# Two-layer residual trunk: window mixing, stick-breaking attention, squared-ReLU MLPs

A Trainium2 kernel in Tile, and a series of changes to it. Each change is traced through the code, then its result is given.

The kernel runs 512 tokens through two layers: a windowed mixing block, an MLP, an attention block over eight head pairs, and a second MLP, with RMS norms around each. Matrix operands are split into a high and a low F32R part, and TensorE accumulates their products into `ps` tiles, eight PSUM slots of one bank each; ScalarE and VectorE read the banks back into SBUF. Weights are queued by `want` in the order of use and prepared by `make`, and `place` puts them into three `w` slots and one `wx` slot, every fourth counted attention weight going to `wx`. Attention follows the entries of `ATT_ORDER`: `P` projects keys and queries, `S` scores and weighs, `T` transposes, `A` multiplies by values, `O` projects out; `end()` follows `END_ORDER` with five engines in manual order. Tile derives the semaphores from the accesses, and a slot passes to the next tile of its tag once every access of its holder is done.

## The inputs

The reference program's inputs, by name, type and shape:

~~~text
x: float32 [1, 512, 1024]
pool_w: float32 [1, 4, 256, 256]
pool_scale: float32 [1, 1024]
w_q: float32 [1, 1024, 1024]
w_kv: float32 [1024, 2048]
kv_norm_g: float32 [1024]
w_o: float32 [1, 1024, 1024]
w_up: float32 [2, 1024, 4096]
w_down: float32 [2, 4096, 1024]
mix_pre_g: float32 [2, 1024]
mix_post_g: float32 [2, 1024]
mlp_pre_g: float32 [2, 1024]
mlp_post_g: float32 [2, 1024]
~~~

## The kernel

This version passes the check below. Parts that the changes do not touch are left out, as marked.

~~~python
from contextlib import ExitStack, nullcontext
from functools import partial
import numpy as np
import concourse.bass as bass
import concourse.tile as tile
from concourse import mybir
from concourse._compat import with_exitstack
F32 = mybir.dt.float32
F32R = mybir.dt.float32r
ACT = mybir.ActivationFunctionType
ALU = mybir.AluOpType
P = 128
D = 1024
S = 512
T = S // P
KC = D // P
FF = 4096
NJ = FF // P
GRP = 4
GROUPS = (2, 3, 3, 3, 3)
MOST = max(GROUPS)
HEADS = 16
HD = 64
PAIRS = HEADS // 2
WINDOWS = (2, 4, 8, 16)
EPS = 1e-6
TINY = 1e-24
TS = [slice(t * P, (t + 1) * P) for t in range(T)]
NS = [slice(0, 512), slice(512, 1024)]
SEG = {3: (0, 512), 2: (512, 384), 1: (896, 256), 0: (1152, 128)}
NSEG = 1280
MIX_ORDER = [
# ... lines 33 to 36 left out
    n01 m20 s31 n10 h00 n11 i1 t01 l00 t11 s20 t10 f30 g31 m30 h10 k1 h01 h11 l01 s30 l10 s21 l11 i2 V3
    z6 u0 V2 g30 i3 a31 a21 S31 a30 S21 u1 g20 S30 a20 W3 S20 k2 n30 u2 W2 n31 n21 n20 t21 k3 t31 h21
    t30 h31 t20 l21 u3 h30 l31 h20 l30 l20""".split()
]
ATT_ORDER = [
    (w[0], int(w[1]), [int(c) for c in w[2:]])
    for w in """H001 N2 H101 N3 H023 H123 P0 S0 P1 T0 S1 A0 P2 T1 S2 A1 P3 T2 O00123 A2 S3 P4 V201 T3 A3
    S4 P5 T4 V223 S5 A4 P6 V301 T5 S6 A5 V323 P7 T6 E1""".split()
]
END_ORDER = [
    (w if w.startswith("d7") else w.rstrip("0123456789"), [int(c) for c in w if c.isdigit() and not w.startswith("d7")])
    for w in """D6 R0 R1 z01 z00 x01 z02 x00 z11 x02 z12 y02 sc0 A60 y01 y00 x11 z10 oc60 A61 y11 x10 od60 E01 y10
    mu0 oc61 x12 E00 y12 od61 sc1 T00 hh6 T02 T01 ah00 O00 ah02 d7h ah01 O01 hl6 al02 F01 mu1 E11 ov01
    T11 al00 T10 ah11 al01 F11 ah10 al11 T12 A70 al10 ah12 d7l al12 ov00 A71 oc70 od70 O10 oc71 od71 F00
    ov10 hh7 O11 hl7 G01 ov11 G00 ev01 G11 ev00 s01 E10 ev11 s00 g01 s11 F10 V0 g00 G10 a01 O20 a00 S01
    ev10 S00 O21 ov20 s10 W0 g11 O30 V1 ov21 n01 g10 n00 t01 a11 t00 h01 O31 ov30 a10 S11 E20 ov31 i1
    l01 F20 S10 k1 G20 i0 W1 E21 ev20 R3 n11 k0 s20 F21 t11 h00 g20 G21 R2 E31 h11 l00 ev21 F31 n10 l11
    s21 t10 G31 h10 g21 V2 E30 ev31 a20 s31 F30 l10 S20 G30 a21 i2 u0 ev30 S21 s30 wt2 W2 H g31 g30 vt3 n20 V3 H
    u1 n21 a31 i3 a30 k2 S31 t20 S30 t21 wt3 W3 H h20 u2 l20 n31 k3 n30 h21 t31 t30 h31 l21 u3 h30 l31 l30""".split()
]
def last_steps(text):
    return [(w[0], [int(c) for c in w[1:]]) for w in text.split()]
MLP_ORDER = [
    last_steps("""p00012 p01012 p003 v00 s00 p013 v01 s01 g00 g01 V0 p100123 v10 s10 a00 S00 a01 S01 g10 W0
# ... lines 61 to 67 left out
R_SCALE, R_MIX_POST0, R_MLP_PRE0, R_MLP_POST0, R_MIX_POST1, R_MLP_POST1 = range(6)
C_MIX_PRE0, C_KV, C_MIX_PRE1, C_MLP_PRE1 = range(4)
@with_exitstack
def trunk(ctx, tc, x, consts, grow, pw, wup, wdn, wq, wk, wv, wo, out):
    nc = tc.nc
    pool = lambda name, bufs=1, **kw: ctx.enter_context(tc.tile_pool(name=name, bufs=bufs, **kw))
    keep = pool("keep")
    work = pool("work")
    wts = pool("wts")
    psum = pool("psum", 8, space=bass.MemoryType.PSUM)
    dram = pool("dram", space=bass.MemoryType.DRAM)
    nc.scalar.preload_act_table_set("sigmoid_and_others")
    uid = [0]
    def name(s):
        uid[0] += 1
        return f"{s}{uid[0]}"
    def ps():
        return psum.tile([P, 512], F32, tag="ps", name=name("ps"))
    xt = [keep.tile([P, D], F32, tag=f"x{t}", name=f"x{t}") for t in range(T)]
    eye = keep.tile([P, P + 4 * KC], F32, tag="eye", name="eye")
    ident, gc = eye[:, :P], eye[:, P:]
    for n in NS:
        nc.sync.dma_start(xt[0][:, n], x[TS[0], n])
    mhalf = keep.tile([P, 1], F32, tag="mhalf", name="mhalf")
    nc.vector.memset(mhalf, -0.5)
    xn3 = work.tile([P, 3, D], F32, tag="xn3", name="xn3")
    turn = [0]
    def xn_tile():
        turn[0] += 1
        return xn3[:, turn[0] % 3]
    def spare_tile():
        return work.tile([P, D], F32, tag="spare", name=name("spare"))
    def gain_row(r, t=None):
        t = work.tile([P, D], F32, tag="grow", name=name("grow")) if t is None else t
        nc.sync.dma_start(t, grow[r : r + 1, :].broadcast_to((P, D)))
        return t
    behind, latest = {}, {}
    def weight(src, tiles, scaled=None, raw=None):
        if raw is None:
            raw = wts.tile([P, D], F32, tag="raw", bufs=2, name=name("raw"))
        nc.sync.dma_start(raw, src)
        def later(engine):
            return tc.issue_after(behind[engine].ins) if engine in behind else nullcontext()
        if scaled is not None:
            with later("pool"):
                scaled(raw)
        hi, lo = tiles
        with later("act"):
            nc.scalar.copy(hi, raw)
        with later("dve"):
            nc.vector.tensor_tensor(out=lo, in0=raw, in1=hi.bitcast(F32), op=ALU.subtract)
        return hi, lo
    def gains(lo, n):
        def scaled(raw):
            for k in range(n):
                c = raw[:, k * D // n : (k + 1) * D // n]
                nc.scalar.mul(c, c, gc[:, lo + k : lo + k + 1])
        return scaled
    gate, queue, made, ahead, dn_pool, att_pool, dn_raw = [False], [], {}, 4, [None], [None], {}
    def want(key, src, scaled=None):
        queue.append((key, src, scaled))
    def place(k):
        if k[0] == "dn":
            return dn_pool[0].pop(0)
        if k == ("o", 6):
            both = att_pool[0].tile([P, 2, D], F32R, tag="v", bufs=2, name=name("w"))
        else:
            count[0] += 1
            fourth = k[0] in "vkqo" and count[0] % 4 == 0 or k[0] == "up" and k[2] == 1
            both = wts.tile([P, 2, D], F32R, tag="wx" if fourth else "w", bufs=1 if fourth else 3, name=name("w"))
        return [both[:, 0], both[:, 1]]
    apart, kept, going = [], {}, []
    def split_apart(mp):
        if going and going[0] is not None and going[0][1] == 3:
            k, _, raw, hi, _ = going.pop(0)
            kept[k] = dram.tile([2, P, D], F32, tag=f"kept{len(kept)}", name=name("kept"))
            for n, t in enumerate((hi.bitcast(F32), raw)):
                latest["sp"] = nc.sync.dma_start(kept[k][n], t)
        if apart:
            k, src, scaled = apart.pop(0)
            n = len(apart) % 5
            if n < 3:
                raw = mp.tile([P, D], F32, tag="apart", bufs=3, name=name("apart"))
            else:
                raw = spare_tile() if n == 3 else work.tile([P, D], F32, tag="grow", name=name("apart"))
# ... lines 153 to 166 left out
    def make():
        k, src, scaled = queue.pop(0)
        if k in kept:
            made[k] = place(k)
            for n, t in enumerate(made[k]):
                latest["sp"] = nc.sync.dma_start(t.bitcast(F32), kept[k][n])
            return
        made[k] = weight(src, place(k), scaled, dn_raw.pop(k, None))
    def fill(n=1):
        if gate[0]:
            behind.update(latest)
        for _ in range(n):
            if queue and len(made) < ahead and (queue[0][0][0] != "dn" or dn_pool[0]):
                make()
    def get(key):
        while key not in made:
            make()
        return made.pop(key)
    for l in range(2):
        if l == 1:
            n = len(queue)
            for what, i, part in ATT_ORDER:
                if what == "H" and not i and 0 in part:
                    for h in range(4):
                        want(("v", 0, h), wv[h], gains(C_KV * KC + 2 * h, 2))
                elif what == "V" and 0 in part:
                    for h in range(2):
                        want(("v", i, h), wv[2 * i + h], gains(C_KV * KC + 4 * h, 4))
                elif what == "P":
                    want(("k", i), wk[i], gains(C_KV * KC, KC))
                    want(("q", i), wq[i], gains(C_MIX_PRE1 * KC, KC))
                elif what == "O" or what == "E":
                    for c in range(2 * i, 2 * i + 2 if what == "O" else PAIRS):
                        want(("o", c), wo[c])
            apart.extend(x for x in queue[n:] if x[0] not in [("o", c) for c in range(2)])
            queue[n - GRP : n + GRP] = queue[n : n + GRP] + queue[n - GRP : n]
        for j in range(NJ):
            want(("up", l, j), wup[l, j])
        for j in range(NJ - GRP, NJ):
            want(("dn", l, j), wdn[l, j])
    def split(src, hi, lo):
        latest["act"] = nc.scalar.copy(hi, src)
        latest["dve"] = nc.vector.tensor_tensor(out=lo, in0=src, in1=hi.bitcast(F32), op=ALU.subtract)
    def square_sum(src, junk, st, col):
        latest["act"] = nc.scalar.activation(junk, src, ACT.Square, scale=D**-0.5, accum_out=st[:, col : col + 1])
    def total(st, col, eps, op=ALU.add, engine=None):
        (engine or nc.gpsimd).tensor_scalar(
            out=st[:, col + 2 : col + 3], in0=st[:, col : col + 1], scalar1=st[:, col + 1 : col + 2],
            scalar2=eps, op0=ALU.add, op1=op,
        )
    def power(st, col):
        r = st[:, col + 3 : col + 4]
        latest["pool"] = nc.gpsimd.tensor_tensor(out=r, in0=st[:, col + 2 : col + 3], in1=mhalf, op=ALU.pow)
        return r
    def mm3(dst, ah, al, bh, bl, start, stop):
        nc.tensor.matmul(dst, ah, bh, start=start, stop=False)
        nc.tensor.matmul(dst, ah, bl, start=False, stop=False)
        nc.tensor.matmul(dst, al, bh, start=False, stop=stop)
    xnh = keep.tile([P, KC, S], F32R, tag="xnh", name="xnh")
    xnl = keep.tile([P, KC, S], F32R, tag="xnl", name="xnl")
    mlp_eps, normed_by, early = {}, {}, []
    class Update:
        def __init__(self, t, gpost, scaled, eps=EPS, gpre=None, final=False, xn=None, gcol=None):
            self.t, self.gpost, self.scaled, self.eps = t, gpost, scaled, eps
            self.gpre, self.gcol, self.final = gpre, gcol, final
            self.xn = xn_tile() if xn is None else xn
            self.st = keep.tile([P, 8], F32, tag=f"stat{t}", bufs=4, name=name("stat"))
            self.summed = False
            self.cuts = NS
            if final and t == T - 1:
                self.cuts, self.scaled = [NS[0], slice(512, 768), slice(768, 1024)], xn_tile()
        def squares_of(self, n, y):
            square_sum(y, self.xn[:, self.cuts[n]], self.st, (0, 1, 4)[n])
            if n == 1 and len(self.cuts) > 2:
                total(self.st, 0, self.eps)
        def product(self, n, y):
            cut = self.cuts[n]
            return nc.vector.tensor_tensor(out=self.scaled[:, cut], in0=y, in1=self.gpost[:, cut], op=ALU.mult)
        def first_total(self, engine=None):
            total(self.st, 0, self.eps, engine=engine)
            self.summed = True
# ... lines 248 to 256 left out
        def add_part(self, n):
            x, cut = xt[self.t], self.cuts[n]
            latest["dve"] = nc.vector.scalar_tensor_tensor(
                out=x[:, cut], in0=self.scaled[:, cut], scalar=self.r, in1=x[:, cut], op0=ALU.mult, op1=ALU.add
            )
        def squares_of_x(self, n):
            cut = self.cuts[n]
            square_sum(xt[self.t][:, cut], self.xn[:, cut], self.st, 4 + n)
        def second_total(self, engine=None):
            if self.gpre is None and self.gcol is None:
                total(self.st, 4, EPS, engine=engine)
            else:
                total(self.st, 4, TINY, ALU.max, engine=engine)
            self.summed = True
        def rstd(self):
            normed_by[self.t] = self
            if not self.summed:
                self.second_total()
            self.r = power(self.st, 4)
        def homogeneous_eps(self):
            m, q, r = self.st[:, 6:7], self.st[:, 0:1], self.r
            e = mlp_eps[self.t] = keep.tile([P, 1], F32, tag=f"eps{self.t}", bufs=2, name=name("eps"))
            nc.vector.tensor_scalar(out=q, in0=m, scalar1=EPS, scalar2=r, op0=ALU.add, op1=ALU.mult)
            nc.vector.tensor_scalar(out=q, in0=q, scalar1=r, scalar2=None, op0=ALU.mult)
            nc.vector.scalar_tensor_tensor(out=e, in0=q, scalar=EPS, in1=q, op0=ALU.mult, op1=ALU.mult)
        def norm_part(self, n):
            src, dst = xt[self.t][:, n], self.xn[:, n]
            if self.gpre is None:
                latest["act"] = nc.scalar.mul(dst, src, self.r)
            else:
                latest["dve"] = nc.vector.scalar_tensor_tensor(
                    out=dst, in0=src, scalar=self.r, in1=self.gpre[:, n], op0=ALU.mult, op1=ALU.mult
                )
        def transposes(self, h):
            pt = ps()
            for c in range(4):
                k = 4 * h + c
                nc.tensor.transpose(pt[:, TS[c]], self.xn[:, k * P : (k + 1) * P], ident)
            return pt
        def parts(self, h, pt):
            ks = slice(4 * h, 4 * h + 4)
            return pt.rearrange("p (k c) -> p k c", k=4), xnh[:, ks, TS[self.t]], xnl[:, ks, TS[self.t]]
        def high(self, h, pt):
            v, hi, lo = self.parts(h, pt)
            if self.gcol is None:
                latest["act"] = nc.scalar.copy(hi, v)
                return
            for c in range(4):
                k = self.gcol + 4 * h + c
                latest["act"] = nc.scalar.mul(hi[:, c], v[:, c], gc[:, k : k + 1])
        def low(self, h, pt):
            v, hi, lo = self.parts(h, pt)
            if self.gcol is None:
                latest["dve"] = nc.vector.tensor_tensor(out=lo, in0=v, in1=hi.bitcast(F32), op=ALU.subtract)
                return
            for c in range(4):
                k = self.gcol + 4 * h + c
                latest["dve"] = nc.vector.scalar_tensor_tensor(
                    out=lo[:, c], in0=v[:, c], scalar=gc[:, k : k + 1], in1=hi[:, c].bitcast(F32),
                    op0=ALU.mult, op1=ALU.subtract,
                )
        def transpose(self):
            for h in range(2):
                pt = self.transposes(h)
                self.high(h, pt)
                self.low(h, pt)
    pending = {}
    def need(*tiles):
        for t in tiles:
            if t in pending:
                pending.pop(t).transpose()
    def contract(lhs, w, y, first, tiles):
        last = len(lhs) - 1
        for t in tiles:
# ... lines 331 to 352 left out
        def evacuate(t, n):
            part = y[t][:, ups[t].cuts[n]]
            nc.vector.tensor_tensor(out=part, in0=bank.pop((t, n)), in1=part, op=ALU.add)
        def add(t, n):
            ups[t].add_part(n)
            if l == 1:
                cut = ups[t].cuts[n]
                nc.sync.dma_start(out[TS[t], cut], xt[t][:, cut])
        def transposes(t, h):
            bank["t", t, h] = ups[t].transposes(h)
# ... lines 363 to 377 left out
    def y_tiles():
        return [work.tile([P, D], F32, tag=f"y{t}", name=name(f"y{t}")) for t in range(T)]
    class Seven:
        PRODUCTS = (
            (0, "r11", "w11", 0, 0), (1, "s3", "t3", 1, 1), (0, "s2", "t2", 1, 0), (1, "r22", "t4", 1, 0),
            (0, "s1", "t1", 1, 1), (2, "r12", "w21", 0, 0), (0, "s4", "w22", 0, 1),
        )
        def __init__(self, l, first, n, mp):
            self.l, self.first, self.n, self.mp = l, first, n, mp
            self.banks, self.written, self.operands = {}, None, {}
        def load(self, second):
# ... lines 389 to 391 left out
            else:
                w = self.w1 = self.mp.tile([P, MOST, D], F32, tag="w1", name=name("w1"))
            src = wdn[self.l, self.first : self.first + 2 * n].rearrange("(n k) p d -> k p n d", k=2)
            nc.sync.dma_start(w[:, :n], src[1 if second else 0])
        def squares(self):
            self.r = self.mp.tile([P, 2, MOST, S], F32, tag="r", bufs=2, name=name("r"))
        def part(self, b):
            return self.r[:, b % 2, b // 2]
        def left(self, i):
# ... lines 401 to 403 left out
            if i == 0:
                self.s1 = self.mp.tile([P, MOST, S // 2], F32, tag="s1", name=name("s1"))
# ... lines 406 to 414 left out
            a = self.mp.tile([P, 2, MOST, S // 2], F32R, tag="a", bufs=2, name=name("a"))
            split(src, a[:, 0, :n], a[:, 1, :n])
            return a
        def right(self, i):
            n, key = self.n, self.PRODUCTS[i][2]
            w11, w12, w21, w22 = (w[:, :n, h] for w in (self.w1, self.w2) for h in NS)
            if i == 0:
                self.e = self.mp.tile([P, MOST, 512], F32, tag="e", name=name("e"))
# ... lines 423 to 433 left out
            w = self.mp.tile([P, 2, MOST, 512], F32R, tag="w", bufs=2, name=name("w"))
            split(src, w[:, 0, :n], w[:, 1, :n])
            return w
        def make(self, i):
            self.operands[i] = self.left(i), self.right(i)
        def product(self, i, y, first):
            a, w = self.operands.pop(i)
            at, _, _, tokens, half = self.PRODUCTS[i]
# ... lines 442 to 457 left out
    def mlp(l, mp, update):
# ... lines 459 to 466 left out
        def up(j, pu=None):
# ... lines 468 to 473 left out
            else:
                r = mp.tile([P, S], F32, tag="rp", name=name("rp"))
            nc.scalar.activation(r, pu, ACT.Relu)
            nc.scalar.activation(r, r, ACT.Square)
            if j >= plain:
                if j < plain + 3:
                    if j == plain:
                        squares.append(mp.tile([P, 3, 2, S], F32R, tag="r", bufs=2, name=name("sq")))
                    a = squares[0][:, j - plain]
                else:
                    a = work.tile([P, 2, S], F32R, tag="spare", name=name("sq"))
# ... lines 485 to 489 left out
        if l == 0:
            apart_hi[0] = wts.tile([P, 2, D], F32R, tag="wx", name=name("wx"))
# ... lines 492 to 510 left out
        for g, group in enumerate(groups):
# ... lines 512 to 522 left out
            for i in range(7):
# ... lines 524 to 537 left out
                elif i == 5:
                    piece = lambda tag, k, bufs=1: mp.tile([P, k, D], F32R, tag=tag, bufs=bufs, name=name("dn"))
                    w, e, x = piece("w1", 3), piece("e", 1), piece("w", 3, 2)
                    c, d = (piece("apart", 1, 3)[:, 0] for _ in range(2))
                    dn_raw["dn", l, NJ - 2] = mp.tile([P, D], F32, tag="apart", bufs=3, name=name("dn"))
# ... lines 543 to 552 left out
        finish(l, squares[1:], w, y, lambda t, y: update(t, y, gpost))
    def up_block(pu, w, cols, last=False):
        wh = w[0].rearrange("p (k c) -> p k c", k=KC)
        wl = w[1].rearrange("p (k c) -> p k c", k=KC)
        def low(k):
            nc.tensor.matmul(pu[:, cols], wl[:, k, :], xnh[:, k, cols], start=False, stop=k == KC - 1)
        for k in range(KC):
            nc.tensor.matmul(pu[:, cols], wh[:, k, :], xnh[:, k, cols], start=k == 0, stop=False)
            nc.tensor.matmul(pu[:, cols], wh[:, k, :], xnl[:, k, cols], start=False, stop=False)
            if not last:
                low(k)
        if last:
            for k in range(KC):
                low(k)
    with tc.tile_pool(name="mix0", bufs=1, reuse_waits="tile") as mp:
        warm = mp.tile([P, 512], mybir.dt.bfloat16, tag="warm", name="warm")
        nc.gpsimd.memset(warm, 0.0)
        BW = P + max(WINDOWS)
        bands = [mp.tile([P, 4 * BW], F32, tag=f"band{i}", name=f"band{i}") for i in range(2)]
        row = mp.tile([P, D], F32, tag="row", name="row")
        nc.vector.memset(row, 0.0)
        ones = mp.tile([P, P], F32, tag="ones", name="ones")
# ... lines 575 to 580 left out
        wpool = [mp.tile([P, D], F32, tag=f"pw{i}", name=f"pw{i}") for i in range(2)]
# ... lines 582 to 588 left out
        scale = mp.tile([P, D], F32, tag="scale", name="scale")
        junk = mp.tile([P, D], F32, tag="junk", name="junk")
        pwarm = ps()
        left, stats, ups, ys, own = {}, {}, {}, {}, {}
        BLOCKS = [range(0, 3), range(3, 6), range(6, 8)]
        def busy(n):
            for _ in range(n):
                nc.tensor.matmul(pwarm, warm[:, :P], warm, start=True, stop=True)
        def scale_row(n):
            left["r", n] = ps()
            nc.tensor.matmul(left["r", n], ones, row[:, NS[n]], start=True, stop=True)
        def scale_copy(n):
            nc.scalar.copy(scale[:, NS[n]], left.pop(("r", n)))
# ... lines 602 to 609 left out
        def first_squares(t, n=None):
            if t not in stats:
                stats[t] = keep.tile([P, 8], F32, tag=f"stat{t}", bufs=4, name=name("stat"))
# ... lines 613 to 617 left out
        def first_norm(t):
            total(stats[t], 0, EPS)
            left["v", t] = power(stats[t], 0)
        def band(t):
            own[t] = mp.tile([P, 4 * BW], F32, tag=f"own{t}", name=f"own{t}")
            nc.vector.tensor_scalar(
                out=own[t], in0=bands[min(t, 1)], scalar1=left.pop(("v", t)), scalar2=None, op0=ALU.mult
            )
# ... lines 626 to 633 left out
        def copied(t, i):
            if t not in ys:
                ys[t] = mp.tile([P, KC, BW], F32, tag=f"y{t}", name=f"y{t}")
# ... lines 637 to 641 left out
        def reached(t, h):
            b = slice(4 * h, 4 * h + 4)
            first = ys[t][:, b, : max(WINDOWS)]
            nc.vector.tensor_tensor(out=first, in0=first, in1=ys[t - 1][:, b, P:], op=ALU.add)
        def mixed(t, h):
            if t not in ups:
                xn = mp.tile([P, D], F32, tag="xn", name="xn") if t == T - 1 else None
                ups[t] = Update(t, gpost, mp.tile([P, D], F32, tag=f"m{t}", name=f"m{t}"), gpre=gpre0, xn=xn)
# ... lines 650 to 655 left out
        def transposes(t, h):
            left["t", t, h] = ups[t].transposes(h)
        def load_up(j):
            k, src, _ = queue.pop(0)
            assert k == ("up", 0, j)
            if j < 2:
                raw = wts.tile([P, D], F32, tag="raw", bufs=2, name=name("raw"))
            else:
                raw = mp.tile([P, D], F32, tag=f"raw{j}", name=name("raw"))
            nc.sync.dma_start(raw, src)
            left["L", j] = raw, place(k)
        def high_up(j):
            raw, (hi, lo) = left["L", j]
            latest["act"] = nc.scalar.copy(hi, raw)
        def low_up(j):
            raw, (hi, lo) = left["L", j]
            latest["dve"] = nc.vector.tensor_tensor(out=lo, in0=raw, in1=hi.bitcast(F32), op=ALU.subtract)
        def half_up(j):
            early.append((ps(), left.pop(("L", j))[1]))
            up_block(*early[j], slice(0, S // 2))
# ... lines 676 to 692 left out
    with tc.tile_pool(name="mlp0", bufs=1, reuse_waits="tile") as mp:
        mlp(0, mp, lambda t, y, gpost: Update(t, gpost, y, mlp_eps[t]))
    with tc.tile_pool(name="att", bufs=1, reuse_waits="tile") as ap:
        att_pool[0] = ap
        def value_tile(u):
            return ap.tile([P, T, 4, 2, HD], F32R, tag="v", bufs=2, name=name("v"))
        def value_parts(v, s, src):
            pv4 = src.rearrange("p (h d) -> p h d", h=4)
            nc.scalar.copy(v[:, s, :, 0, :], pv4)
            nc.vector.tensor_tensor(
                out=v[:, s, :, 1, :], in0=pv4, in1=v[:, s, :, 0, :].bitcast(F32), op=ALU.subtract
            )
        half_w, half_bank = [], {}
        def half_values(i, part):
            if not half_w:
                half_w.extend(get(("v", 0, h)) for h in range(4))
                for u in range(2):
                    vs[u] = None, value_tile(u)
            for s in part:
# ... lines 712 to 718 left out
                if i == 1:
                    for u in range(2):
                        value_parts(vs[u][1], s, half_bank[s][:, u * 256 : u * 256 + 256])
            if i == 1 and T - 1 in part:
                fill(ahead)
        def values(u, part):
            if u not in vs:
                vs[u] = [get(("v", u, h)) for h in range(2)], value_tile(u)
            w, v = vs[u]
            for s in part:
                pv = ps()
                for k in range(KC):
                    c = slice((k % 4) * 256, (k % 4) * 256 + 256)
                    mm3(
                        pv[:, :256], xnh[:, k, TS[s]], xnl[:, k, TS[s]],
                        w[k // 4][0][:, c], w[k // 4][1][:, c], k == 0, k == KC - 1,
                    )
                value_parts(v, s, pv[:, :256])
        def project(key):
            pq = ps()
            up_block(pq, get(key), slice(0, S))
            return pq
        def qk_tile(tag):
            return ap.tile([P, S], F32R, tag=tag, name=name(tag))
        half = [slice(0, HD), slice(HD, P)]
        kls = [qk_tile(f"kl{a}") for a in range(2)]
        with tc.issue_after(latest["pool"].ins):
            for a in range(2):
                nc.gpsimd.memset(kls[a][half[1 - a], :].bitcast(F32), 0.0)
        def queries_keys(p):
            qs, ks = [], []
            pk = project(("k", p))
            for a in range(2):
                k, kl, own, other = qk_tile(f"k{a}"), kls[a], half[a], half[1 - a]
                nc.scalar.copy(k[own, :], pk[own, :])
                latest["act"] = nc.scalar.copy(k[other, :], pk[own, :])
                latest["dve"] = nc.vector.tensor_tensor(
                    out=kl[own, :], in0=pk[own, :], in1=k[own, :].bitcast(F32), op=ALU.subtract
                )
                ks.append(k)
            fill()
            pq = project(("q", p))
            for a in range(2):
                q, own, other = qk_tile(f"q{a}"), half[a], half[1 - a]
                latest["act"] = nc.scalar.copy(q[own, :], pq[own, :])
                latest["dve"] = nc.vector.tensor_tensor(
                    out=q[other, :], in0=pq[own, :], in1=q[own, :].bitcast(F32), op=ALU.subtract
                )
                qs.append(q)
            fill()
            return qs, ks
        begin = ap.tile([P, NSEG], mybir.dt.bfloat16, tag="begin", name="begin")
        us = [ap.tile([P, NSEG + 1], F32, tag=f"u{a}", name=f"u{a}") for a in range(2)]
        with tc.issue_after(latest["pool"].ins):
            nc.gpsimd.memset(begin, 0.0)
            for lo, n in SEG.values():
                c = min(n - P, 1)
                d = begin[:, lo + n - P - c : lo + n]
                nc.gpsimd.affine_select(
                    out=d, in_=d, pattern=[[-1, P + c]], base=c - 1, channel_multiplier=1,
                    compare_op=ALU.not_equal, fill=1.0,
                )
            for at in [lo for lo, n in SEG.values()] + [NSEG]:
                for u in us:
                    nc.gpsimd.memset(u[:, at : at + 1], 0.0)
        class Head:
            SCORES = (((3,), 0), ((2,), 512), ((1, 0), 896))
            TURNS = ((0,), (1, 3), (2,))
            def __init__(self, qk, p, a):
                self.qk, self.p, self.a, self.u = qk, p, a, us[a]
                self.pz, self.pt, self.parts, self.to = {}, {}, {}, {}
            def scores(self, b):
                q, k, kl = self.qk[0][self.a], self.qk[1][self.a], kls[self.a]
                pz = self.pz[b] = ps()
                o = 0
                for i in self.SCORES[b][0]:
                    n = max(256, (i + 1) * P)
                    nc.tensor.matmul(pz[:, o : o + n], q[:, TS[i]], k[:, :n], start=True, stop=False)
                    nc.tensor.matmul(pz[:, o : o + n], q[:, TS[i]], kl[:, :n], start=False, stop=True)
                    o += n
            def against(self, b):
                tiles, at = self.SCORES[b]
                o = 0
                for i in tiles:
                    n = SEG[i][1]
                    nc.scalar.activation(
                        self.u[:, at + o + 1 : at + o + n], self.pz[b][:, o + 1 : o + n], ACT.Sigmoid, scale=-0.125
                    )
                    o += n
            def for_(self, b):
                if b not in self.to:
                    if not self.to:
                        self.w = ap.tile([P, NSEG], F32, tag="w", bufs=2, name=name("w"))
                    self.to[b] = True
                tiles, at = self.SCORES[b]
                n = sum(SEG[i][1] for i in tiles)
                nc.scalar.activation(self.w[:, at : at + n], self.pz[b][:, :n], ACT.Sigmoid, scale=0.125)
            def scan(self):
                self.e = ap.tile([P, NSEG], F32, tag="e", name=name("e"))
                nc.vector.tensor_tensor_scan(
                    out=self.e[:, ::-1], data0=self.u[:, 1:][:, ::-1], data1=begin[:, ::-1],
                    initial=0.0, op0=ALU.mult, op1=ALU.max,
                )
            def weigh(self):
                nc.vector.tensor_tensor(out=self.w, in0=self.w, in1=self.e, op=ALU.mult)
            def turn(self, b):
                pt = ps()
                c = 0
                n = sum(T - s for s in self.TURNS[b]) * P
                hi, lo = (
                    ap.tile([P, n], F32R, tag=f"{x}{n}", bufs=4 if n == S else 2, name=name(x)) for x in ("ah", "al")
                )
                for s in self.TURNS[b]:
                    self.parts[s] = hi, lo, c
                    for i in range(s, T):
                        at = SEG[i][0] + s * P
                        nc.tensor.transpose(pt[:, c : c + P], self.w[:, at : at + P], ident)
                        c += P
                self.pt[b] = pt[:, :n], hi, lo
            def high(self, b):
                src, hi, lo = self.pt[b]
                latest["act"] = nc.scalar.copy(hi, src)
            def low(self, b):
                src, hi, lo = self.pt[b]
                latest["dve"] = nc.vector.tensor_tensor(out=lo, in0=src, in1=hi.bitcast(F32), op=ALU.subtract)
            def products(self, v):
                po = self.po = ps()
                for s in range(T):
                    c = self.parts[s][2]
                    for n in range(2):
                        nc.tensor.matmul(
                            po[:, s * P :], v[:, s, (2 * self.p + self.a) % 4].rearrange("p a d -> p (a d)"),
                            self.parts[s][n][:, c : c + S - s * P],
                            start=n == 0 and s == 0, stop=n == 1 and s == T - 1,
                        )
            def out_low(self, o):
                nc.scalar.copy(o[half[self.a], :], self.po[half[1], :])
            def out(self, o):
                own = half[self.a]
                nc.vector.tensor_tensor(out=o[own, :], in0=self.po[half[0], :], in1=o[own, :], op=ALU.add)
        def weights(p):
            hs = [Head(qk[p], p, a) for a in range(2)]
            for x in hs:
                for b in range(3):
                    x.scores(b)
                    x.against(b)
                    x.for_(b)
                x.scan()
                x.weigh()
            return hs
        def transposed(hs):
            for x in hs:
                for b in range(3):
                    x.turn(b)
                    x.high(b)
                    x.low(b)
        def pair_tile(p):
            if p < PAIRS - 1:
                both = ap.tile([P, D], F32R, tag="ohl", bufs=5, name=name("ohl"))
            else:
                both = ap.tile([P, NSEG], F32R, tag="e", name=name("ohl"))[:, :D]
            return both[:, NS[0]], both[:, NS[1]]
        def o_tile():
            return ap.tile([P, S], F32, tag="o", name=name("o"))
        def mix_pair(p, v):
            o = o_tile()
            for x in heads[p]:
                x.products(v)
                x.out_low(o)
                x.out(o)
            os[p] = pair_tile(p)
            split(o, *os[p])
        vs, os, wos, y = {}, {}, {}, y_tiles()
        def out_proj(u, tiles):
            if u not in wos:
                wos[u] = [get(("o", 2 * u + c)) for c in range(2)]
            contract([os[2 * u + c] for c in range(2)], wos[u], y, u == 0, tiles)
        def end():
# ... lines 897 to 900 left out
            def hold():
                held.append(latest["pool"].ins)
            def released(i):
                if held:
                    info = mybir.DependencyInfo(mybir.DependencyClass.Sync, mybir.DependencyReason.DATA)
                    tc.add_manual_dep(i.ins, held.pop().name, info, reason="port")
            def projected(key, t, n, pairs, first, stop):
                if first:
                    bank[key, t, n] = ps()
# ... lines 910 to 916 left out
            def added(key, t, n):
                part = y[t][:, NS[n]]
                nc.vector.tensor_tensor(out=part, in0=bank.pop((key, t, n)), in1=part, op=ALU.add)
            def update(t):
                if t not in ups:
                    ups[t] = Update(t, gpost1, y[t], gcol=C_MLP_PRE1 * KC)
                return ups[t]
            def products(q, a):
                heads[q][a].products(vs[q // 2][1])
            def out_low(q, a):
                if q not in o:
                    o[q] = o_tile()
                heads[q][a].out_low(o[q])
            def high(q):
                os[q] = pair_tile(q)
                latest["act"] = nc.scalar.copy(os[q][0], o[q])
            def low(q):
                latest["dve"] = nc.vector.tensor_tensor(
                    out=os[q][1], in0=o[q], in1=os[q][0].bitcast(F32), op=ALU.subtract
                )
            def transposes(t, h):
                bank["t", t, h] = ups[t].transposes(h)
            def taken(*key):
                return queue.pop([k for k, _, _ in queue].index(key))
            def load_out(c, parts):
                if c not in w:
                    taken("o", c)
                    w[c] = [None, None] if c == 7 else place(("o", c))
                for n in parts:
                    if c == 7:
                        w[c][n] = ap.tile([P, NSEG], F32R, tag="w", bufs=2, name=name("w"))[:, :D]
                    nc.sync.dma_start(w[c][n].bitcast(F32), kept["o", c][n])
            def load_up(j):
                src = taken("up", 1, j)[1]
                up[j] = wts.tile([P, D], F32, tag="raw", bufs=2, name=name("raw"))
                nc.sync.dma_start(up[j], src)
            def high_up(j):
                up[j] = up[j], place(("up", 1, j))
                latest["act"] = nc.scalar.copy(up[j][1][0], up[j][0])
            def low_up(j):
                raw, (hi, lo) = up[j]
                latest["dve"] = nc.vector.tensor_tensor(out=lo, in0=raw, in1=hi.bitcast(F32), op=ALU.subtract)
                released(latest["dve"])
            def half_up(j):
                early.append((ps(), up[j][1]))
                up_block(*early[j], slice(0, S // 2), j == 2)
            last_heads = heads[last]
            steps = {
                "z": lambda a, b: last_heads[a].scores(b), "x": lambda a, b: last_heads[a].against(b),
                "y": lambda a, b: last_heads[a].for_(b), "sc": lambda a: last_heads[a].scan(),
                "mu": lambda a: last_heads[a].weigh(), "T": lambda a, b: last_heads[a].turn(b),
                "ah": lambda a, b: last_heads[a].high(b), "al": lambda a, b: last_heads[a].low(b),
                "A": products, "oc": out_low, "od": lambda q, a: heads[q][a].out(o[q]), "hh": high, "hl": low,
                "O": lambda t, n: projected("O", t, n, (2, 3), True, True), "ov": lambda t, n: added("O", t, n),
                "E": lambda t, n: projected("E", t, n, (4, 5), True, False),
                "F": lambda t, n: projected("E", t, n, (6,), False, False),
                "G": lambda t, n: projected("E", t, n, (7,), False, True), "ev": lambda t, n: added("E", t, n),
                "s": lambda t, n: update(t).squares_of(n, y[t][:, NS[n]]),
                "g": lambda t, n: released(ups[t].product(n, y[t][:, NS[n]])), "H": hold,
                "vt": lambda t: ups[t].first_total(nc.vector), "wt": lambda t: ups[t].second_total(nc.vector),
                "V": lambda t: ups[t].first_rstd(), "a": lambda t, n: (ups[t].add_part(n), released(latest["dve"])),
                "S": lambda t, n: ups[t].squares_of_x(n), "W": lambda t: ups[t].rstd(),
                "n": lambda t, n: ups[t].norm_part(NS[n]), "t": transposes,
# ... lines 980 to 983 left out
            on = mybir.EngineType
            with tc.manual_schedule(engines={on.PE, on.Activation, on.DVE, on.Pool, on.SP}):
                for step, which in END_ORDER:
                    steps[step](*which)
        def until(key):
            while key not in made:
                make()
        qk, heads, gpost1 = {}, {}, None
        def step(what, i, part):
            nonlocal gpost1
            if what == "H":
                half_values(i, part)
            elif what == "V":
                values(i, part)
            elif what == "N":
                need(i)
            elif what == "P":
                qk[i] = queries_keys(i)
                if i == PAIRS - 1:
                    until(("o", 5))
            elif what == "S":
                gate[0] = True
                heads[i] = weights(i)
                fill()
            elif what == "T":
                transposed(heads[i])
                behind.update(latest)
            elif what == "A":
                mix_pair(i, vs[i // 2][1])
            elif what == "O" and part:
                out_proj(i, part)
                if i == 0:
                    with tc.issue_after(latest["sp"].ins):
                        gpost1 = gain_row(R_MIX_POST1)
        first = [what for what, _, _ in ATT_ORDER].index("P") + 1
        with tc.manual_schedule(engines={mybir.EngineType.PE}):
            for x in ATT_ORDER[:first]:
                step(*x)
        for x in ATT_ORDER[first:-1]:
            step(*x)
        end()
    with tc.tile_pool(name="mlp1", bufs=1, reuse_waits="tile") as mp:
        mlp(1, mp, lambda t, y, gpost: Update(t, gpost, y, mlp_eps[t], final=True))
def constants(gains):
    s, t = np.arange(P)[:, None], np.arange(P)[None, :]
    eye = (s == t).astype(np.float32)
    first, later = [], []
    for w in WINDOWS:
        inside = ((s <= t) & (s > t - w)).astype(np.float32)
        before = ((s - P > t - w).astype(np.float32) / np.float32(w))[:, : max(WINDOWS)]
        first.extend((inside / np.minimum(t + 1, w).astype(np.float32) - eye, before))
        later.extend((inside / np.float32(w) - eye, before))
    return np.concatenate([eye, gains, *first, *later], axis=1).astype(np.float32)
def kernel(x, pool_w, pool_scale, w_q, w_kv, kv_norm_g, w_o, w_up, w_down,
           mix_pre_g, mix_post_g, mlp_pre_g, mlp_post_g):
    import concourse.bacc as bacc
    from concourse.bass_utils import run_bass_kernel_spmd
    a = {k: np.asarray(v) for k, v in locals().items() if not k.startswith(("bacc", "run"))}
    col = lambda g: g.reshape(KC, P).T
    blocks = lambda w, n: w.reshape(KC, P, -1, n).transpose(2, 1, 0, 3)
    wv = np.concatenate([
        blocks(w, n).reshape(-1, P, c, D).transpose(0, 2, 1, 3).reshape(4, P, D)
# ... lines 1046 to 1067 left out
    for key, v in arrays.items():
        v = np.ascontiguousarray(v)
        given[f"in_{key}"] = v
        args.append(nc.dram_tensor(f"in_{key}", v.shape, mybir.dt.from_np(v.dtype), kind="ExternalInput").ap())
    args.append(nc.dram_tensor("out_0", (S, D), F32, kind="ExternalOutput").ap())
# ... lines 1073 to 1077 left out
~~~

## The check

Each version is built for the chip and then run in the instruction-level simulator with its race detector on. The run must end, and the outputs must be finite and agree with the reference within bounds. A version can fail by a data race (a PSUM bank conflict among them), a semaphore race, a deadlock, NaN or inf, wrong values, a read of memory that it has not written, or a refusal by the build. The simulator fills memory that was never written with NaN and refuses most reads of bytes that still belong to an earlier tile. Tile gives a tile its slot at its first write; tiles of one tag take their slots in the order in which the code first writes them, while other ready work may be reordered; a deadlock over slots is found when the kernel is built.

## Change 1, to the kernel above

~~~diff
--- before.py
+++ after.py
@@ -40,8 +40,8 @@
 ]
 ATT_ORDER = [
     (w[0], int(w[1]), [int(c) for c in w[2:]])
-    for w in """H001 N2 H101 N3 H023 H123 P0 S0 P1 T0 S1 A0 P2 T1 S2 A1 P3 T2 O00123 A2 S3 P4 V201 T3 A3
-    S4 P5 T4 V223 S5 A4 P6 V301 T5 S6 A5 V323 P7 T6 E1""".split()
+    for w in """H001 N2 H101 N3 H023 H123 P0 S0 P1 T0 S1 A0 P2 T1 S2 A1 P3 O001 T2 O023 S3 A2 P4 V201 T3 S4
+    A3 P5 V22 T4 V23 S5 A4 P6 V30 T5 V31 S6 A5 V323 P7 T6 E1""".split()
 ]
 END_ORDER = [
     (w if w.startswith("d7") else w.rstrip("0123456789"), [int(c) for c in w if c.isdigit() and not w.startswith("d7")])
~~~

The change reorders `ATT_ORDER`: the first output projection is split into `O001` and `O023`, `V223` and `V301` are split by tile, and `S4` moves before `A3`. Two things are to be checked: whether each `("o", c)` weight enters `queue` exactly as often as `out_proj` takes it, and whether `gpost1` and its `grow` slot stay right over every `O` step with `i == 0`.

`elif what == "O" or what == "E":` runs for `O001` and `O023`, so `("o", 0)` and `("o", 1)` are each queued twice. `out_proj` calls `get` only under `if u not in wos`, so it takes each once. `make` pops the surplus pair too, and each `place` raises `count[0]`. After 32 layer-0 `up` keys, 28 attention keys instead of 26 precede `("o", 2)`. So `("o", 5)` is number 64, a multiple of four, and takes the single `wx` slot, which `("o", 3)`, number 60, took in the version it starts from.

Both `O` steps load `gpost1` from one row; the first tile has no reader, so its `grow` slot passes on.

In `end()`, `high_up(1)`, entry `i1`, places `("up", 1, 1)`, always in `wx`. Its copy waits for `("o", 5)`, last read by `E30`. On PE `E30` stands behind `t11`; `t11` reads what `n11` writes on ScalarE; `n11` stands behind `i1`. `manual_schedule` fixes both orders, so the circle closes. `R0` and `R1` keep both `raw` slots, and `R3` gets none.

Verdict: it deadlocks.

Result: the version deadlocked.

~~~text
DeadlockException: Deadlock detected!
Tile grow1004_7662 (needed by I-7663, InstDMACopy from kernel.py::102) is waiting for a slot of tag 'grow' of pool 'work' (bufs=1); all of that tag's slots are held by grow524_4031.
Tile raw760_5374 (needed by I-5375, InstDMACopy from kernel.py::952) is waiting for a slot of tag 'raw' of pool 'wts' (bufs=2); all of that tag's slots are held by raw700_5028, raw701_5030.
Tile w757_5348 (needed by I-5349, InstTensorCopy from kernel.py::955) is waiting for a slot of tag 'wx' of pool 'wts' (bufs=1); all of that tag's slots are held by w680_4970.
If the tiles on a line above must be live at the same time, raise bufs= for their tag or give some of them another tag.
  line 1073, in kernel: with tile.TileContext(nc, schedule_with_timeline_sim=True) as tc:
~~~

## Change 2, to the kernel above

~~~diff
--- before.py
+++ after.py
@@ -40,12 +40,12 @@
 ]
 ATT_ORDER = [
     (w[0], int(w[1]), [int(c) for c in w[2:]])
-    for w in """H001 N2 H101 N3 H023 H123 P0 S0 P1 T0 S1 A0 P2 T1 S2 A1 P3 T2 O00123 A2 S3 P4 V201 T3 A3
-    S4 P5 T4 V223 S5 A4 P6 V301 T5 S6 A5 V323 P7 T6 E1""".split()
+    for w in """H001 N2 H101 N3 H023 H123 P0 S0 P1 T0 S1 A0 P2 T1 S2 A1 P3 O001 T2 O023 S3 A2 P4 V201 T3 S4
+    A3 P5 V22 T4 V23 S5 A4 P6 V30 T5 V31 S6 A5 V323 P7 T6 E1""".split()
 ]
 END_ORDER = [
     (w if w.startswith("d7") else w.rstrip("0123456789"), [int(c) for c in w if c.isdigit() and not w.startswith("d7")])
-    for w in """D6 R0 R1 z01 z00 x01 z02 x00 z11 x02 z12 y02 sc0 A60 y01 y00 x11 z10 oc60 A61 y11 x10 od60 E01 y10
+    for w in """D6 R0 R1 z1 z0 x01 z2 x00 x02 y02 sc0 A60 y01 y00 x11 oc60 A61 y11 x10 od60 E01 y10
     mu0 oc61 x12 E00 y12 od61 sc1 T00 hh6 T02 T01 ah00 O00 ah02 d7h ah01 O01 hl6 al02 F01 mu1 E11 ov01
     T11 al00 T10 ah11 al01 F11 ah10 al11 T12 A70 al10 ah12 d7l al12 ov00 A71 oc70 od70 O10 oc71 od71 F00
     ov10 hh7 O11 hl7 G01 ov11 G00 ev01 G11 ev00 s01 E10 ev11 s00 g01 s11 F10 V0 g00 G10 a01 O20 a00 S01
@@ -195,7 +195,7 @@
                 elif what == "P":
                     want(("k", i), wk[i], gains(C_KV * KC, KC))
                     want(("q", i), wq[i], gains(C_MIX_PRE1 * KC, KC))
-                elif what == "O" or what == "E":
+                elif what == "O" and 0 in part or what == "E":
                     for c in range(2 * i, 2 * i + 2 if what == "O" else PAIRS):
                         want(("o", c), wo[c])
             apart.extend(x for x in queue[n:] if x[0] not in [("o", c) for c in range(2)])
@@ -741,32 +741,16 @@
         def qk_tile(tag):
             return ap.tile([P, S], F32R, tag=tag, name=name(tag))
         half = [slice(0, HD), slice(HD, P)]
-        kls = [qk_tile(f"kl{a}") for a in range(2)]
-        with tc.issue_after(latest["pool"].ins):
-            for a in range(2):
-                nc.gpsimd.memset(kls[a][half[1 - a], :].bitcast(F32), 0.0)
         def queries_keys(p):
-            qs, ks = [], []
-            pk = project(("k", p))
-            for a in range(2):
-                k, kl, own, other = qk_tile(f"k{a}"), kls[a], half[a], half[1 - a]
-                nc.scalar.copy(k[own, :], pk[own, :])
-                latest["act"] = nc.scalar.copy(k[other, :], pk[own, :])
-                latest["dve"] = nc.vector.tensor_tensor(
-                    out=kl[own, :], in0=pk[own, :], in1=k[own, :].bitcast(F32), op=ALU.subtract
-                )
-                ks.append(k)
-            fill()
-            pq = project(("q", p))
-            for a in range(2):
-                q, own, other = qk_tile(f"q{a}"), half[a], half[1 - a]
-                latest["act"] = nc.scalar.copy(q[own, :], pq[own, :])
-                latest["dve"] = nc.vector.tensor_tensor(
-                    out=q[other, :], in0=pq[own, :], in1=q[own, :].bitcast(F32), op=ALU.subtract
-                )
-                qs.append(q)
-            fill()
-            return qs, ks
+            both = []
+            for what in "kq":
+                src = project((what, p))
+                hi, lo = qk_tile(f"{what}h"), qk_tile(f"{what}l")
+                latest["act"] = nc.scalar.copy(hi, src)
+                latest["dve"] = nc.vector.tensor_tensor(out=lo, in0=src, in1=hi.bitcast(F32), op=ALU.subtract)
+                both.append((hi, lo))
+                fill()
+            return both
         begin = ap.tile([P, NSEG], mybir.dt.bfloat16, tag="begin", name="begin")
         us = [ap.tile([P, NSEG + 1], F32, tag=f"u{a}", name=f"u{a}") for a in range(2)]
         with tc.issue_after(latest["pool"].ins):
@@ -787,15 +771,6 @@
             def __init__(self, qk, p, a):
                 self.qk, self.p, self.a, self.u = qk, p, a, us[a]
                 self.pz, self.pt, self.parts, self.to = {}, {}, {}, {}
-            def scores(self, b):
-                q, k, kl = self.qk[0][self.a], self.qk[1][self.a], kls[self.a]
-                pz = self.pz[b] = ps()
-                o = 0
-                for i in self.SCORES[b][0]:
-                    n = max(256, (i + 1) * P)
-                    nc.tensor.matmul(pz[:, o : o + n], q[:, TS[i]], k[:, :n], start=True, stop=False)
-                    nc.tensor.matmul(pz[:, o : o + n], q[:, TS[i]], kl[:, :n], start=False, stop=True)
-                    o += n
             def against(self, b):
                 tiles, at = self.SCORES[b]
                 o = 0
@@ -856,15 +831,34 @@
             def out(self, o):
                 own = half[self.a]
                 nc.vector.tensor_tensor(out=o[own, :], in0=self.po[half[0], :], in1=o[own, :], op=ALU.add)
+        def scores(hs, b):
+            (kh, kl), (qh, ql) = hs[0].qk
+            for x in hs:
+                x.pz[b] = ps()
+            o = 0
+            for i in Head.SCORES[b][0]:
+                n = SEG[i][1]
+                for m, (x, y) in enumerate(((qh, kh), (qh, kl), (ql, kh))):
+                    for h in hs:
+                        own = half[h.a]
+                        nc.tensor.matmul(
+                            h.pz[b][:, o : o + n], x[own, TS[i]], y[own, :n], start=m == 0, stop=m == 2,
+                        )
+                o += n
         def weights(p):
             hs = [Head(qk[p], p, a) for a in range(2)]
+            for b in range(3):
+                scores(hs, b)
             for x in hs:
                 for b in range(3):
-                    x.scores(b)
                     x.against(b)
+            hs[0].scan()
+            for x in hs:
+                for b in range(3):
                     x.for_(b)
-                x.scan()
-                x.weigh()
+            hs[0].weigh()
+            hs[1].scan()
+            hs[1].weigh()
             return hs
         def transposed(hs):
             for x in hs:
@@ -962,7 +956,7 @@
                 up_block(*early[j], slice(0, S // 2), j == 2)
             last_heads = heads[last]
             steps = {
-                "z": lambda a, b: last_heads[a].scores(b), "x": lambda a, b: last_heads[a].against(b),
+                "z": lambda b: scores(last_heads, b), "x": lambda a, b: last_heads[a].against(b),
                 "y": lambda a, b: last_heads[a].for_(b), "sc": lambda a: last_heads[a].scan(),
                 "mu": lambda a: last_heads[a].weigh(), "T": lambda a, b: last_heads[a].turn(b),
                 "ah": lambda a, b: last_heads[a].high(b), "al": lambda a, b: last_heads[a].low(b),
~~~

The change reorders `ATT_ORDER`, replaces the per-head key and query tiles by packed high and low tiles, and computes both heads' scores together with three products per segment. Two things are to be checked: whether the eight `ps` slots suffice, in first-write order, for six open score banks beside the other users, and whether each head's products accumulate only its own half into its own `pz` bank.

`weights` calls `scores` three times, and each call takes two `ps` tiles: six of eight banks. `against` and `for_` read them on ScalarE. `for_` writes one of two `w` tiles of `ap`, freed by the preceding `T`, whose banks come earlier in code order. No score bank waits for a later one, and two remain. In `end()`, `z1 z0 z2 A60 A61` take eight; `y02 y01 y00` and `od60` stand before `E01`, do not need it, and free four.

`queries_keys` returns `(kh, kl)` then `(qh, ql)`, the order that `scores` unpacks. `x[own, TS[i]]` and `y[own, :n]` use `own = half[h.a]`, so each head contracts its own 64 partitions into `h.pz[b]`. In bank 2, tile 1 fills columns 0-255 and finishes its three products before tile 0 starts at 256. The Trainium skill's page "PSUM — Partial Sum Buffer" states that a starting matmul clears the written-bits, not the data, so tile 1 survives. `against` advances by the same `SEG[i][1]`. `0 in part` queues `("o", 0)` and `("o", 1)` once.

Verdict: it passes the check.

Result: the version passed the check.

## Change 3, on top of change 2

~~~diff
--- before.py
+++ after.py
@@ -97,9 +97,10 @@
         return xn3[:, turn[0] % 3]
     def spare_tile():
         return work.tile([P, D], F32, tag="spare", name=name("spare"))
+    rows = []
     def gain_row(r, t=None):
         t = work.tile([P, D], F32, tag="grow", name=name("grow")) if t is None else t
-        nc.sync.dma_start(t, grow[r : r + 1, :].broadcast_to((P, D)))
+        rows.append(nc.sync.dma_start(t, grow[r : r + 1, :].broadcast_to((P, D))))
         return t
     behind, latest = {}, {}
     def weight(src, tiles, scaled=None, raw=None):
@@ -119,9 +120,10 @@
         return hi, lo
     def gains(lo, n):
         def scaled(raw):
-            for k in range(n):
-                c = raw[:, k * D // n : (k + 1) * D // n]
-                nc.scalar.mul(c, c, gc[:, lo + k : lo + k + 1])
+            m = max(n, 4)
+            for k in range(m):
+                c, at = raw[:, k * D // m : (k + 1) * D // m], lo + k * n // m
+                nc.scalar.mul(c, c, gc[:, at : at + 1])
         return scaled
     gate, queue, made, ahead, dn_pool, att_pool, dn_raw = [False], [], {}, 4, [None], [None], {}
     def want(key, src, scaled=None):
@@ -192,8 +194,11 @@
                 elif what == "V" and 0 in part:
                     for h in range(2):
                         want(("v", i, h), wv[2 * i + h], gains(C_KV * KC + 4 * h, 4))
-                elif what == "P":
+                elif what == "K":
                     want(("k", i), wk[i], gains(C_KV * KC, KC))
+                elif what in "PQ":
+                    if ("k", i) not in [k for k, _, _ in queue]:
+                        want(("k", i), wk[i], gains(C_KV * KC, KC))
                     want(("q", i), wq[i], gains(C_MIX_PRE1 * KC, KC))
                 elif what == "O" and 0 in part or what == "E":
                     for c in range(2 * i, 2 * i + 2 if what == "O" else PAIRS):
@@ -1006,15 +1011,12 @@
                 mix_pair(i, vs[i // 2][1])
             elif what == "O" and part:
                 out_proj(i, part)
-                if i == 0:
+                if gpost1 is None:
                     with tc.issue_after(latest["sp"].ins):
                         gpost1 = gain_row(R_MIX_POST1)
-        first = [what for what, _, _ in ATT_ORDER].index("P") + 1
         with tc.manual_schedule(engines={mybir.EngineType.PE}):
-            for x in ATT_ORDER[:first]:
+            for x in ATT_ORDER[:-1]:
                 step(*x)
-        for x in ATT_ORDER[first:-1]:
-            step(*x)
         end()
     with tc.tile_pool(name="mlp1", bufs=1, reuse_waits="tile") as mp:
         mlp(1, mp, lambda t, y, gpost: Update(t, gpost, y, mlp_eps[t], final=True))
~~~

The change puts all attention steps before `end()` under a manual PE schedule, applies `gains` in at least four chunks, loads `gpost1` once, and prepares `K` and `Q` steps. Two things are to be checked: whether PE program order can always advance given the `ps`, `w` and `wx` slots, and whether each chunk in `scaled` is multiplied by the column of `gc` that belongs to it.

`for x in ATT_ORDER[:-1]` puts PE in code order, so every slot it needs must be freed without later PE work. Banks are read by ScalarE and VectorE into tiles that are free by then: `w` of `ap` (two) after the preceding `T`, `ah` and `al` (four of 512 columns, two of 256) after the preceding `A`, the key and query tiles after the preceding `S`, the `v` tiles after `A1` and `A3`. Six score banks leave two. Among weights, `V201` holds two `w` until `V23`; `("k", 5)` is the third `w` and `("q", 5)` the `wx`, and `P6` follows `V23`. `V30` to `V323` hold one `w` and `wx`; `P7` reuses the two `w` that `P6` emptied.

`gains` is called with `n` of 2, 4 or 8. For 4 and 8, `m == n` and `at` is `lo + k`. For 2, `m` is 4: chunks of 256 columns take `lo`, `lo`, `lo + 1`, `lo + 1`, so each 512-column half keeps its own column of `gc`. `what in "PQ"` queues `k`, then `q`, once per pair. `gpost1` is loaded at `O001`, ahead of `end()`.

Verdict: it passes the check.

Result: the version passed the check.

## Change 4, on top of change 2

~~~diff
--- before.py
+++ after.py
@@ -40,7 +40,7 @@
 ]
 ATT_ORDER = [
     (w[0], int(w[1]), [int(c) for c in w[2:]])
-    for w in """H001 N2 H101 N3 H023 H123 P0 S0 P1 T0 S1 A0 P2 T1 S2 A1 P3 O001 T2 O023 S3 A2 P4 V201 T3 S4
+    for w in """H001 N2 H101 N3 H023 H123 P0 S0 P1 T0 S1 A0 P2 T1 S2 A1 O001 P3 T2 O023 S3 A2 P4 V201 T3 S4
     A3 P5 V22 T4 V23 S5 A4 P6 V30 T5 V31 S6 A5 V323 P7 T6 E1""".split()
 ]
 END_ORDER = [
@@ -195,7 +195,7 @@
                 elif what == "P":
                     want(("k", i), wk[i], gains(C_KV * KC, KC))
                     want(("q", i), wq[i], gains(C_MIX_PRE1 * KC, KC))
-                elif what == "O" and 0 in part or what == "E":
+                elif what == "O" or what == "E":
                     for c in range(2 * i, 2 * i + 2 if what == "O" else PAIRS):
                         want(("o", c), wo[c])
             apart.extend(x for x in queue[n:] if x[0] not in [("o", c) for c in range(2)])
@@ -1009,12 +1009,9 @@
                 if i == 0:
                     with tc.issue_after(latest["sp"].ins):
                         gpost1 = gain_row(R_MIX_POST1)
-        first = [what for what, _, _ in ATT_ORDER].index("P") + 1
         with tc.manual_schedule(engines={mybir.EngineType.PE}):
-            for x in ATT_ORDER[:first]:
+            for x in ATT_ORDER[:-1]:
                 step(*x)
-        for x in ATT_ORDER[first:-1]:
-            step(*x)
         end()
     with tc.tile_pool(name="mlp1", bufs=1, reuse_waits="tile") as mp:
         mlp(1, mp, lambda t, y, gpost: Update(t, gpost, y, mlp_eps[t], final=True))
~~~

The change moves `O001` before `P3`, drops the `0 in part` condition when output weights are wanted, and puts all attention steps before `end()` under a manual PE schedule. Two things are to be checked: whether `queue` holds each `("o", c)` key exactly as often as it is taken, and whether the `w` and `wx` slots are released in an order that the fixed PE order permits.

`O001` and `O023` both satisfy `elif what == "O" or what == "E":`, so `queue` receives `("o", 0)` and `("o", 1)` twice each. `out_proj` fetches them once, guarded by `if u not in wos`. The unread pair still passes through `make` and `place`, adding two to `count[0]`.

During the attention steps slots come free in PE order: `wos[0]` ends at `O023`, ahead of `P4`, and the weights of `V201` end at `V23`, ahead of `P6`. The surplus moves the last holder of `wx`. With 32 layer-0 `up` keys and 28 attention keys before `("o", 2)`, `("o", 5)` is number 64 and takes `wx`. In the version it starts from, `("o", 3)`, number 60, had it and was finished at `O31`.

In `end()` five engines run in manual order. `i1`, `high_up(1)`, must write `("up", 1, 1)` into `wx` and waits on ScalarE for `E30`, the last reader of `("o", 5)`. PE reaches `E30` only past `t11`. `t11` needs `n11`, a `nc.scalar.mul` queued behind `i1`. Nothing can move, and `R3` finds both `raw` slots held by `R0` and `R1`.

Verdict: it deadlocks.

Result: the version deadlocked.

~~~text
DeadlockException: Deadlock detected!
Tile grow1002_7671 (needed by I-7672, InstDMACopy from kernel.py::102) is waiting for a slot of tag 'grow' of pool 'work' (bufs=1); all of that tag's slots are held by grow520_4020.
Tile raw758_5386 (needed by I-5387, InstDMACopy from kernel.py::946) is waiting for a slot of tag 'raw' of pool 'wts' (bufs=2); all of that tag's slots are held by raw698_5032, raw699_5034.
Tile w755_5360 (needed by I-5361, InstTensorCopy from kernel.py::949) is waiting for a slot of tag 'wx' of pool 'wts' (bufs=1); all of that tag's slots are held by w678_4973.
If the tiles on a line above must be live at the same time, raise bufs= for their tag or give some of them another tag.
  line 1064, in kernel: with tile.TileContext(nc, schedule_with_timeline_sim=True) as tc:
~~~

## Change 5, on top of change 2

~~~diff
--- before.py
+++ after.py
@@ -741,16 +741,32 @@
         def qk_tile(tag):
             return ap.tile([P, S], F32R, tag=tag, name=name(tag))
         half = [slice(0, HD), slice(HD, P)]
+        kls = [qk_tile(f"kl{a}") for a in range(2)]
+        with tc.issue_after(latest["pool"].ins):
+            for a in range(2):
+                nc.gpsimd.memset(kls[a][half[1 - a], :].bitcast(F32), 0.0)
         def queries_keys(p):
-            both = []
-            for what in "kq":
-                src = project((what, p))
-                hi, lo = qk_tile(f"{what}h"), qk_tile(f"{what}l")
-                latest["act"] = nc.scalar.copy(hi, src)
-                latest["dve"] = nc.vector.tensor_tensor(out=lo, in0=src, in1=hi.bitcast(F32), op=ALU.subtract)
-                both.append((hi, lo))
-                fill()
-            return both
+            qs, ks = [], []
+            pk = project(("k", p))
+            for a in range(2):
+                k, kl, own, other = qk_tile(f"k{a}"), kls[a], half[a], half[1 - a]
+                nc.scalar.copy(k[own, :], pk[own, :])
+                latest["act"] = nc.scalar.copy(k[other, :], pk[own, :])
+                latest["dve"] = nc.vector.tensor_tensor(
+                    out=kl[own, :], in0=pk[own, :], in1=k[own, :].bitcast(F32), op=ALU.subtract
+                )
+                ks.append(k)
+            fill()
+            pq = project(("q", p))
+            for a in range(2):
+                q, own, other = qk_tile(f"q{a}"), half[a], half[1 - a]
+                latest["act"] = nc.scalar.copy(q[own, :], pq[own, :])
+                latest["dve"] = nc.vector.tensor_tensor(
+                    out=q[other, :], in0=pq[own, :], in1=q[own, :].bitcast(F32), op=ALU.subtract
+                )
+                qs.append(q)
+            fill()
+            return qs, ks
         begin = ap.tile([P, NSEG], mybir.dt.bfloat16, tag="begin", name="begin")
         us = [ap.tile([P, NSEG + 1], F32, tag=f"u{a}", name=f"u{a}") for a in range(2)]
         with tc.issue_after(latest["pool"].ins):
@@ -1006,15 +1022,12 @@
                 mix_pair(i, vs[i // 2][1])
             elif what == "O" and part:
                 out_proj(i, part)
-                if i == 0:
+                if gpost1 is None:
                     with tc.issue_after(latest["sp"].ins):
                         gpost1 = gain_row(R_MIX_POST1)
-        first = [what for what, _, _ in ATT_ORDER].index("P") + 1
         with tc.manual_schedule(engines={mybir.EngineType.PE}):
-            for x in ATT_ORDER[:first]:
+            for x in ATT_ORDER[:-1]:
                 step(*x)
-        for x in ATT_ORDER[first:-1]:
-            step(*x)
         end()
     with tc.tile_pool(name="mlp1", bufs=1, reuse_waits="tile") as mp:
         mlp(1, mp, lambda t, y, gpost: Update(t, gpost, y, mlp_eps[t], final=True))
~~~

The change restores the per-head tiles and `kls` in `queries_keys`, loads `gpost1` once, and puts all attention steps before `end()` under a manual PE schedule. Two things are to be checked: whether what `queries_keys` returns matches, in order and content, what `scores` unpacks from `hs[0].qk`, and whether the fixed PE order can always advance with the eight `ps` slots.

`queries_keys` returns `qs, ks`, which are `[q0, q1]` and `[k0, k1]`, one tile per head. `scores` unpacks `(kh, kl), (qh, ql) = hs[0].qk`, key parts first, then query parts. So `kh` is `q0`, `kl` is `q1`, `qh` is `k0` and `ql` is `k1`. All are `[P, S]` tiles written in both halves, so no shape or unwritten byte stops them.

PE order can advance: six of eight banks hold scores, `against` reads them into `u`, and `for_` into `w` tiles that the preceding `T` freed.

The values do not hold. Head 0 uses rows `half[0]`, and its products are `k0` by `q0`, `k0` by `q1` and `k1` by `q0`. The first has keys on the rows and queries on the columns, the transpose of what the causal lengths in `SEG` assume. The third adds head 1's keys, copied there by `k[other, :]`, at full size. In `half[1]`, head 1 gets `k0` by `q1`; its own `k1` meets only the low part in `q0`. `kls` is never read by `scores`. The sigmoids and the scan work on these scores, and the output is wrong.

Verdict: it gives wrong values.

Result: the version gave wrong values.

~~~text
output 0 (1, 512, 1024): relative error 3.270e-01 (under 2e-2 is asked for); farthest at (0, 35, 749): 2.5769925117492676 for 6.929418087005615
~~~

## Change 6, on top of change 2

~~~diff
--- before.py
+++ after.py
@@ -40,7 +40,7 @@
 ]
 ATT_ORDER = [
     (w[0], int(w[1]), [int(c) for c in w[2:]])
-    for w in """H001 N2 H101 N3 H023 H123 P0 S0 P1 T0 S1 A0 P2 T1 S2 A1 P3 O001 T2 O023 S3 A2 P4 V201 T3 S4
+    for w in """H001 N2 H101 N3 H023 H123 P0 S0 P1 T0 S1 A0 P2 T1 S2 A1 O001 P3 T2 O023 S3 A2 P4 V201 T3 S4
     A3 P5 V22 T4 V23 S5 A4 P6 V30 T5 V31 S6 A5 V323 P7 T6 E1""".split()
 ]
 END_ORDER = [
@@ -1009,12 +1009,9 @@
                 if i == 0:
                     with tc.issue_after(latest["sp"].ins):
                         gpost1 = gain_row(R_MIX_POST1)
-        first = [what for what, _, _ in ATT_ORDER].index("P") + 1
         with tc.manual_schedule(engines={mybir.EngineType.PE}):
-            for x in ATT_ORDER[:first]:
+            for x in ATT_ORDER[:-1]:
                 step(*x)
-        for x in ATT_ORDER[first:-1]:
-            step(*x)
         end()
     with tc.tile_pool(name="mlp1", bufs=1, reuse_waits="tile") as mp:
         mlp(1, mp, lambda t, y, gpost: Update(t, gpost, y, mlp_eps[t], final=True))
~~~

The change moves `O001` before `P3` in `ATT_ORDER` and puts all attention steps before `end()` under a manual PE schedule. Two things are to be checked: whether the `w` and `wx` slots can hold the weights in `wos[0]` until `O023` while `P3` gets its own, and whether `gpost1` holds the right row after both `O` steps with `i == 0`.

With `O001` ahead of `P3`, the queue runs `("k", 2)`, `("q", 2)`, `("o", 0)`, `("o", 1)`, `("k", 3)`, `("q", 3)`. After 32 layer-0 `up` keys, `("o", 1)` is number 44 and takes `wx`; `("o", 0)` takes one `w`. The two `w` slots emptied by `P2` go to `("k", 3)` and `("q", 3)`: four weights in four slots. `("k", 4)` follows in a slot that `P3` empties. `("q", 4)`, number 48, needs `wx`, freed by `O023`, and PE reaches `P4` only after `O023`. `0 in part` queues the pair once, so `("o", 3)` is number 60 and holds `wx` until `O31`, ahead of `i1`. `V201` holds two `w` until `V23`, `P5` uses the third and `wx`, and `P6` follows `V23`. Each `S` follows the preceding pair's `T`, and each `T` the preceding pair's `A`, so no score or transpose bank waits on later PE work. `os[0]` and `os[1]` come from `A0` and `A1`, both before `O001`.

Both `O` steps meet `if i == 0`, so `gain_row(R_MIX_POST1)` allocates two tiles for the one `grow` slot. The first has no reader; its slot is free once its own DMA is done. The second DMA brings the same row, and `nonlocal gpost1` leaves the name on that second tile. `update` in `end()` is its first use, so it reads the right row.

Verdict: it passes the check.

Result: the version passed the check.

## Change 7, to the kernel above

~~~diff
--- before.py
+++ after.py
@@ -1012,15 +1012,12 @@
                 mix_pair(i, vs[i // 2][1])
             elif what == "O" and part:
                 out_proj(i, part)
-                if i == 0:
+                if gpost1 is None:
                     with tc.issue_after(latest["sp"].ins):
                         gpost1 = gain_row(R_MIX_POST1)
-        first = [what for what, _, _ in ATT_ORDER].index("P") + 1
         with tc.manual_schedule(engines={mybir.EngineType.PE}):
-            for x in ATT_ORDER[:first]:
+            for x in ATT_ORDER[:-1]:
                 step(*x)
-        for x in ATT_ORDER[first:-1]:
-            step(*x)
         end()
     with tc.tile_pool(name="mlp1", bufs=1, reuse_waits="tile") as mp:
         mlp(1, mp, lambda t, y, gpost: Update(t, gpost, y, mlp_eps[t], final=True))
~~~

The change puts all attention steps before `end()` under one manual PE schedule instead of only those through the first `P`, and loads `gpost1` when it is still `None`. Two things are to be checked: whether every PE instruction in program order can get its `ps` slot without waiting on later PE work, and whether weights in the `w` and `wx` slots are released before later keys need them.

`for x in ATT_ORDER[:-1]` gives PE one program order. `weights` takes three `ps` banks per head, six per pair; `against` and `for_` read them and need two `w` tiles of `ap`, emptied by the preceding `T`. A `T` fills four 512-column and two 256-column buffers each of `ah` and `al`, all there are, and each follows the `A` that read the previous set, from `A0` before `T1` to `A5` before `T6`. `P` rewrites the key and query tiles after the preceding `S`. `V201` takes the `v` slot last read in `A1`, `V301` that of `A3`. No bank's readers wait on later PE work.

For weights, count the 32 layer-0 `up` keys first. `V201` holds numbers 49 and 50 in `w` until `V223`; `P5` uses 51 in `w` and 52 in `wx`. `P6` follows `V223`. `V301` holds 55 in `w` and 56 in `wx` until `V323`, and `P7` reuses the slots of `P6`. `("o", 3)`, number 60, holds `wx` until `O31`, which precedes `i1`. The order has one `O` entry, so `gpost1` is loaded once.

Verdict: it passes the check.

Result: the version passed the check.
